# A change to a kernel

A Trainium2 kernel in Tile. Each change is traced through the code before it is run; then its result is given, and at the end why.

## The inputs

From the reference program:

~~~python
D_MODEL = 1024
BATCH = 1
SEQ = 512
DEPTH = 2
CTX_LEN = 256
GRID_W = 64
HEAD_DIM = 64
A_HEADS = 8
A_KV_HEADS = 2
A_WINDOW = 128
A_BLOCK = 128
B_HEADS = 8
NA_KH = 8
NA_KW = 16
NA_QCOLS = 16
NA_BAND = 32
C_HEADS = 4
C_DK = 128
C_DV = 128
D_HEADS = 4
D_DK = 64
D_DV = 128
D_GATE_RANK = 16
D_GATE_NORM = 16.0
CHUNK = 32
N_BRANCH = 4
D_FF = 4 * D_MODEL
ROPE_BASE = 10000.0
EPS = 1e-6
NEG_INF = -1e30
A_QW = A_HEADS * HEAD_DIM
A_KVW = A_KV_HEADS * HEAD_DIM
B_W = B_HEADS * HEAD_DIM
C_KW = C_HEADS * C_DK
C_VW = C_HEADS * C_DV
D_KW = D_HEADS * D_DK
D_VW = D_HEADS * D_DV
BRANCH_W = 512
IN_NAMES = ('a_q', 'a_k', 'a_v', 'b_q', 'b_k', 'b_v', 'c_q', 'c_f_fwd', 'c_f_bwd', 'c_i', 'c_g',
            'd_q', 'd_k', 'd_v', 'd_gk_fwd', 'd_gk_bwd', 'd_g', 'merge')
IN_SIZES = (A_QW, A_KVW, A_KVW, B_W, B_W, B_W, C_KW, C_KW, C_KW, C_VW, C_VW,
            D_KW, D_KW, D_VW, D_GATE_RANK, D_GATE_RANK, D_VW, N_BRANCH * D_MODEL)
IN_WIDTH = sum(IN_SIZES)
def setup_inputs(seed: int = 0) -> dict:
    key = jax.random.key(seed)
    ks = jax.random.split(key, 20)
    f32 = jnp.float32
    def nrm(k, shape, s):
        return jax.random.normal(k, shape, f32) * s
    return {
        'x': nrm(ks[0], (BATCH, SEQ, D_MODEL), 1.0),
        'c': nrm(ks[1], (BATCH, D_MODEL), 1.0),
        'ctx': nrm(ks[2], (BATCH, CTX_LEN, D_MODEL), 1.0),
        'c_ctx': nrm(ks[3], (D_MODEL,), 1.0),
        'w_mod': nrm(ks[4], (DEPTH, D_MODEL, 6 * D_MODEL), 0.5 * D_MODEL ** -0.5),
        'b_mod': nrm(ks[5], (DEPTH, 6 * D_MODEL), 0.02),
        'norm_gains': 1.0 + nrm(ks[6], (DEPTH, 4, D_MODEL), 0.1),
        'w_in': nrm(ks[7], (DEPTH, D_MODEL, IN_WIDTH), D_MODEL ** -0.5),
        'a_sink': nrm(ks[8], (DEPTH, A_HEADS), 0.5),
        'b_rel_bias': nrm(ks[9], (DEPTH, B_HEADS, 2 * NA_KH - 1, 2 * NA_KW - 1), 0.5),
        'c_lower_bounds': nrm(ks[10], (DEPTH, C_KW), 0.1),
        'c_norm': 1.0 + nrm(ks[11], (DEPTH, C_DV), 0.1),
        'd_gate_up': nrm(ks[12], (DEPTH, 2, D_GATE_RANK, D_KW), D_GATE_RANK ** -0.5),
        'd_gate_bias': nrm(ks[13], (DEPTH, 2, D_KW), 0.1),
        'd_norm': 1.0 + nrm(ks[14], (DEPTH, D_DV), 0.1),
        'w_branch': nrm(ks[15], (DEPTH, N_BRANCH, BRANCH_W, D_MODEL), BRANCH_W ** -0.5),
        'w_out': nrm(ks[16], (DEPTH, D_MODEL, D_MODEL), D_MODEL ** -0.5),
        'w_ff1': nrm(ks[17], (DEPTH, D_MODEL, D_FF), D_MODEL ** -0.5),
        'w_ff2': nrm(ks[18], (DEPTH, D_FF, D_MODEL), D_FF ** -0.5),
    }
def setup_inputs(seed=0):
    import zlib
    import numpy as np
    out = dict(_drawn_inputs(seed))
    spreads = {}
    factors = {'a_sink': 8.0, 'b_rel_bias': 4.307, 'c_lower_bounds': 8.0, 'd_gate_bias': 4.201}
    for name, (base, spread) in spreads.items():
        noise = np.random.default_rng([zlib.crc32(name.encode()), seed]).standard_normal(out[name].shape)
        drawn = base * np.exp(spread * noise) if base else spread * noise
        out[name] = __import__('jax').numpy.asarray(drawn.astype(out[name].dtype))
    for name, factor in factors.items():
        out[name] = (out[name] * factor).astype(out[name].dtype)
    return out
~~~

## The kernel

This version passes the check below. Parts that the changes do not touch are left out, as marked.

~~~python
from contextlib import ExitStack
import numpy as np
import concourse.bass as bass
import concourse.tile as tile
from concourse import mybir
F32 = mybir.dt.float32
F32R = mybir.dt.float32r
BF16 = mybir.dt.bfloat16
U8 = mybir.dt.uint8
AF = mybir.ActivationFunctionType
ALU = mybir.AluOpType
AX = mybir.AxisListType
D = 1024
NLAT = 512
NTOK = 768
# ... lines 16 to 19 left out
_SIZES = dict(a_q=512, a_k=128, a_v=128, b_q=512, b_k=512, b_v=512, c_q=512, c_ff=512, c_fb=512, c_i=512,
              c_g=512, d_q=256, d_k=256, d_v=512, gk_f=16, gk_b=16, d_g=512, merge=4096)
_OFF = {}
_o = 0
for _n, _s in _SIZES.items():
    _OFF[_n] = _o
    _o += _s
HALVES = ((0, 384), (384, 384))
LAT = ((0, 512),)
def run_all(gen):
# ... lines 30 to 36 stand in the diff
        self.pos = self.nsplit = self.ndma = self.freed = 0
        self.raw, self.parts = {}, {}
        self.pool_share = 0.0
        self.credit = 0.0
        self.extra = 0
        self.hold = False
    def dma(self):
        i = self.ndma
        if self.hold:
            t = self.b.u("wr")[:, :1024]
        else:
            t = self.b.w.tile([128, 1024], F32, tag="wr", name=f"wr{i}")
        self.b.nc.sync.dma_start(t, self.wp[i])
        self.raw[i] = t
        self.ndma += 1
    def split(self):
        i = self.nsplit
        nc = self.b.nc
        while self.ndma <= i:
            self.dma()
# ... lines 57 to 62 stand in the diff
        nc.scalar.activation(hi, raw, AF.Copy)
        self.credit += self.pool_share
        if self.credit >= 1.0:
            self.credit -= 1.0
            nc.gpsimd.tensor_tensor(lo, raw, hi.bitcast(F32), op=ALU.subtract)
        else:
            nc.vector.tensor_tensor(lo, raw, hi.bitcast(F32), op=ALU.subtract)
        self.parts[i] = (hi, lo)
        self.nsplit += 1
        while not self.hold and self.ndma < min(self.n, self.nsplit + self.NR):
            self.dma()
    def fill(self):
        while not self.hold and self.nsplit < self.n and self.nsplit - self.freed < self.NH:
            self.split()
# ... lines 77 to 81 left out
    def next(self, spec):
        i = self.pos
        self.specs.append(spec)
        self.pos += 1
        if self.nsplit <= i:
            self.split()
        self.fill()
        return self.parts.pop(i)
    def done(self, n=1):
        self.freed += n
class Builder:
# ... lines 93 to 96 left out
        self.side = []
        self.bank = 0
    def nm(self, s):
        self.uid += 1
        return f"{s}_{self.uid}"
    def u(self, name, dt=F32):
        return self.p.tile([128, 1536], dt, tag="u", name=self.nm(name))
    def v(self, name, dt=F32):
        return self.p.tile([128, 1024], dt, tag="v", name=self.nm(name))
    def small(self, shape, name, dt=F32):
        return self.sm.tile(shape, dt, tag="sm", name=self.nm(name))
    def t5(self, name):
        return self.p.tile([128, 512], F32, tag="t", name=self.nm(name))
    def psd(self, name="pd"):
        return self.pd.tile([128, 512], F32, tag="d", name=self.nm(name))
    def pss(self, name="ps"):
        return self.psS.tile([128, 1024], F32, tag="S", name=self.nm(name))
# ... lines 114 to 116 left out
        for _ in range(n):
# ... lines 118 to 123 left out
    def drain(self, left=0):
        while len(self.side) > left:
            run_all(self.side.pop(0))
# ... lines 127 to 129 left out
    def load(self, name, shape, src, after=None):
        t = self.cp.tile(shape, F32, name=name)
        if after is not None:
            self.nc.gpsimd.tensor_copy(t[(slice(None),) + (slice(0, 1),) * (len(shape) - 1)].rearrange(
                "p a b -> p (a b)") if len(shape) == 3 else t[:, 0:1], after)
        self.nc.gpsimd.dma_start(t, src)
        return t
    def consts_first(self):
        nc, a, cp = self.nc, self.a, self.cp
        self.ident = self.load("ident", [128, 128], a["ident"])
        self.ngT = self.load("ngT", [128, 4, 8], a["ngT"])
        self.bmod = self.load("bmod", [128, 2, 6, 8], a["bmod"])
        self.gbias = self.load("gbias", [128, 2, 4], a["gbias"])
        self.mhalf = cp.tile([128, 8], F32, name="mhalf")
        nc.gpsimd.memset(self.mhalf, -0.5)
        self.ones = cp.tile([128, 128], F32, name="ones")
        nc.gpsimd.memset(self.ones, 1.0)
    def consts(self):
        nc, a, cp, load = self.nc, self.a, self.cp, self.load
        after = self.mods[:, 1, 7, 0:1]
        self.gain = load("gain", [128, 4], a["gain"], after)
        lm = self.v("lmask")
        nc.gpsimd.tensor_copy(lm[:, 0:1], after)
        nc.gpsimd.dma_start(lm.rearrange("p (b t) -> p b t", b=8), a["lmask"])
# ... lines 154 to 161 stand in the diff
        self.amask = cp.tile([128, 256], BF16, name="amaskb")
        self.identb = cp.tile([128, 128], BF16, name="identb")
        nc.vector.tensor_copy(self.amask, am[:, :256])
        nc.vector.tensor_copy(self.identb, self.ident)
        lb = cp.tile([128, 6, 4], F32, name="lb")
        c0, c1 = self.clb[:, 0, :], self.clb[:, 1, :]
        nc.vector.tensor_tensor(lb[:, 0], c0, c1, op=ALU.max)
        nc.vector.tensor_tensor(lb[:, 1], c0, lb[:, 0], op=ALU.subtract)
        nc.vector.tensor_tensor(lb[:, 2], c1, lb[:, 0], op=ALU.subtract)
        nc.scalar.activation(lb[:, 1:3], lb[:, 1:3], AF.Exp)
        nc.vector.tensor_tensor(lb[:, 0], lb[:, 1], lb[:, 2], op=ALU.add)
        nc.vector.reciprocal(lb[:, 0], lb[:, 0])
        nc.vector.tensor_tensor(lb[:, 1], lb[:, 1], lb[:, 0], op=ALU.mult)
        nc.vector.tensor_tensor(lb[:, 2], lb[:, 2], lb[:, 0], op=ALU.mult)
        nc.vector.tensor_tensor(lb[:, 3], lb[:, 1], lb[:, 2], op=ALU.add)
        nc.vector.tensor_tensor(lb[:, 4], lb[:, 3], lb[:, 1], op=ALU.subtract)
# ... lines 178 to 183 left out
    def mod_end(self, l, g, nw, mods, k=slice(None)):
# ... lines 185 to 195 left out
        t = self.w.tile([128, 1024], F32, tag="wr", name=self.nm("wm"))
        self.nc.sync.dma_start(t, self.a["wmT"][l * 4 + (0, 1, None, 2, 3)[g], k])
        return t
    def mod_feature(self, groups, mods):
        nc = self.nc
        cb = [self.v("cb") for _ in range(max(n for _, _, n in groups))]
        for w, c in enumerate(cb):
            nc.sync.dma_start(c, self.cdram[w].partition_broadcast(128))
        junk = self.v("mj")
        jobs = [(l, g, nw, k) for l, g, nw in groups for k in range(8)]
        ts = [self.wmT(*jobs[0][:2], 0)]
        yield
        for i, (l, g, nw, k) in enumerate(jobs):
            if i + 1 < len(jobs):
                ts.append(self.wmT(*jobs[i + 1][:2], jobs[i + 1][3]))
            self.mod_dot(ts.pop(0), cb[:nw], mods[:, g, k], junk)
            if k == 7:
                self.mod_end(l, g, nw, mods)
            yield
    def mod_gate(self, l, g, nw, out):
        nc = self.nc
        acc = [self.v("macc") for _ in range(nw)]
# ... lines 218 to 223 left out
            t = self.w.tile([128, 1024], F32, tag="wr", name=self.nm("wm"))
# ... lines 225 to 235 left out
        for _ in range(4):
# ... lines 237 to 246 left out
    def start(self):
        nc, cp, a = self.nc, self.cp, self.a
# ... lines 249 to 270 left out
        src = self.x_src(0, 0)
# ... lines 272 to 298 left out
        def first(k):
# ... lines 300 to 308 left out
            hs = []
            for w, (t0, t1) in enumerate(((0, NLAT), (NLAT, NTOK))):
                h = self.t5("h0")[:, :t1 - t0]
                nc.scalar.activation(h, px[:, t0:t1], AF.Identity, scale=self.mods[:, 1, k, w:w + 1],
                                     bias=self.mods[:, 0, k, w:w + 1])
# ... lines 314 to 322 left out
    def rstd(self, ss, n, scale, eng=None):
# ... lines 324 to 328 left out
    def norm_h(self, x, t, hT, sc, sh, urgent):
# ... lines 330 to 332 left out
        nc.scalar.activation(xn, x, AF.Square, accum_out=ss[:, 0:1])
# ... lines 334 to 336 left out
        ps = self.pss("xT")
# ... lines 338 to 340 left out
        for k in range(8):
            if k % 2:
                nc.scalar.activation(h[:, k * 128:(k + 1) * 128], ps[:, k * 128:(k + 1) * 128], AF.Identity,
                                     scale=sc[:, k:k + 1], bias=sh[:, k:k + 1])
# ... lines 345 to 348 left out
        hi, lo = hT[0][:, :, t * 128:(t + 1) * 128], hT[1][:, :, t * 128:(t + 1) * 128]
        nc.scalar.activation(hi, h3, AF.Copy)
        (nc.vector if urgent else nc.gpsimd).tensor_tensor(lo, h3, hi.bitcast(F32), op=ALU.subtract)
        yield
    def new_hT(self):
        return (self.hp.tile([128, 8, NTOK], F32R, tag="hh", name=self.nm("hTh")),
                self.hp.tile([128, 8, NTOK], F32R, tag="hl", name=self.nm("hTl")))
    def mm3(self, ps, whi, wlo, hhi, hlo, nk, M, t0, n, brk=True):
        nc = self.nc
        tot = 3 * nk
        i = 0
        for w, h in ((whi, hlo), (wlo, hhi), (whi, hhi)):
            for k in range(nk):
                nc.tensor.matmul(ps[:M, :n], w(k)[:, :M], h(k, t0, n), start=(i == 0), stop=(i == tot - 1))
                i += 1
                if brk and i == tot // 2:
                    yield
    def proj(self, l, *items):
        W = self.W
        hh, hl = self.hT
        ws = {}
        for r in range(max(len(it[1]) for it in items)):
            for i, (cols, halves, evac, M) in enumerate(items):
                if r >= len(halves):
                    continue
                if r == 0:
                    ws[i] = [w.rearrange("p (k c) -> p k c", k=8) for w in W.next(("in", l, tuple(cols)))]
                hi3, lo3 = ws[i]
                t0, n = halves[r]
                ps = self.psd()
                yield from self.mm3(ps, lambda k: hi3[:, k], lambda k: lo3[:, k],
                                    lambda k, t, m: hh[:, k, t:t + m], lambda k, t, m: hl[:, k, t:t + m], 8, M, t0, n)
                evac(ps, t0, n)
                if r == len(halves) - 1:
                    W.done()
                yield
    def proj_first(self, l, *items):
        nc, W = self.nc, self.W
        hh, hl = self.hT
        W.hold, W.pool_share = True, 0.5
        ws = [[w.rearrange("p (k c) -> p k c", k=8) for w in W.next(("in", l, tuple(it[0])))] for it in items]
        ps2 = self.pss("pd2")
        ps = [self.psd(), self.psd(), self.psd(), ps2[:, :512], ps2[:, 512:], self.psq()]
        jobs = [(i, t0, n) for i, it in enumerate(items) for t0, n in it[1]]
        self.first(0)
        for k in range(8):
            if k < 7:
                self.first(k + 1)
            for (i, t0, n), p in zip(jobs, ps):
                M = items[i][3]
# ... lines 399 to 402 left out
        for (i, t0, n), p in zip(jobs, ps):
            items[i][2](p, t0, n)
        W.done(len(items))
        W.hold, W.pool_share = False, 1.0
        yield
    def ev_copy(self, dst, scale=1.0):
        def f(ps, t0, n):
            self.nc.scalar.activation(dst[:, t0:t0 + n], ps[:, :n], AF.Copy, scale=scale)
        return f
    def ev_silu(self, dst):
        def f(ps, t0, n):
            self.nc.scalar.activation(dst[:, t0:t0 + n], ps[:, :n], AF.Sigmoid)
            self.nc.vector.tensor_tensor(dst[:, t0:t0 + n], dst[:, t0:t0 + n], ps[:, :n], op=ALU.mult)
        return f
    def ev_perm(self, dst, scale=1.0):
        def f(ps, t0, n):
            nl = min(n, NLAT - t0)
            o = dst[:, :NLAT].rearrange("p (c r) -> p r c", r=8)[:, t0 // 64:(t0 + nl) // 64, :]
            self.nc.scalar.activation(o, ps[:, :nl].rearrange("p (r c) -> p r c", c=64), AF.Copy, scale=scale)
            if nl < n:
                self.nc.scalar.activation(dst[:, NLAT:NLAT + n - nl], ps[:, nl:n], AF.Copy, scale=scale)
        return f
# ... lines 425 to 434 left out
    def rec(self, l, R, ys):
# ... lines 436 to 439 left out
        QP = self.u("QP")
# ... lines 441 to 454 left out
        for lev in range(8):
# ... lines 456 to 473 left out
            if lev:
                qa, ka = self.comb_ap(QP, b, 0, nout), self.comb_ap(KR, b, 0, 6)
# ... lines 476 to 479 left out
                src = pt[:, :2 * pn].rearrange("p (x m e) -> p x m e", x=2, e=2)
# ... lines 481 to 515 left out
        for hh, (r0, dk, zs) in enumerate(heads):
            ps = self.pss("o")
            rows = slice(r0, r0 + dk)
# ... lines 519 to 546 left out
    def halves(self, l, ctx):
        return HALVES if (l == 0 or ctx) else LAT
    def cols(self, name, c0, n=128):
        o = _OFF[name] + c0
        return range(o, o + n)
    def d_gates(self, l, first):
        nc = self.nc
        z = self.u("zgk")
        gup = z[:, NTOK:NTOK + 256]
        nc.sync.dma_start(gup[:48], self.a["gup"][l])
        cols = list(self.cols("gk_f", 0, 16)) + [-1] * 16 + list(self.cols("gk_b", 0, 16)) + [-1] * 80
        def ev(ps, t0, n):
            nc.scalar.activation(z[:48, t0:t0 + n], ps[:48, :n], AF.Copy)
        yield from (self.proj if l else self.proj_first)(l, (cols, HALVES, ev, 48), *first)
        self.dF = [self.u(f"F{p}") for p in range(2)]
        self.side.append(self.d_decays(l, z, self.dF))
    def d_decays(self, l, z, Fs):
# ... lines 564 to 566 left out
        for p in range(2):
            for x in range(2):
                j = 1 - x
                for t0, n in HALVES:
# ... lines 571 to 573 left out
                    nc.scalar.activation(Fs[p][:, x * NTOK + t0:x * NTOK + t0 + n], ps[:, :n], AF.Identity,
                                         bias=self.gbias[:, l, j * 2 + p:j * 2 + p + 1])
# ... lines 576 to 583 left out
        for p in range(2):
            nc.scalar.activation(Fs[p], Fs[p], AF.Exp, scale=1.0 / 16)
        yield
    def d_pair(self, l, p, ys):
        nc = self.nc
        KR, qk = self.u("KR"), self.u("qk")
        q, ksum = qk[:, :NTOK], qk[:, NTOK:]
        zs = [self.u(f"zs{i}") for i in range(2)]
        def ev_k(ps, t0, n):
            nc.scalar.activation(KR[:, t0:t0 + n], ps[:, :n], AF.Copy)
            nc.vector.tensor_copy(KR[:, NTOK + t0:NTOK + t0 + n], KR[:, t0:t0 + n])
            nc.scalar.activation(ksum[:, t0:t0 + n], ps[:, :n], AF.Copy, scale=2.0)
        few = self.halves(l, False)
        if l:
            few = ((0, 256), (256, 256))
        items = [(self.cols("d_k", p * 128), HALVES, ev_k, 128),
                 (self.cols("d_q", p * 128), few, self.ev_copy(q, 0.125), 128)]
# ... lines 601 to 612 stand in the diff
                                     self.ev_silu(zs[i][:, NTOK:]), 128))
        R = dict(KR=KR, F=self.dF[p], q=q, ksum=ksum, heads=[(0, 64, zs[0]), (64, 64, zs[1])],
                 gain=self.gain[:, l * 2 + 1:l * 2 + 2])
        self.side.append(self.rec(l, R, ys))
    def c_head(self, l, h, ys):
        nc = self.nc
        KR, F, qk, zs = self.u("KR"), self.u("F"), self.u("qk"), self.u("zs")
        q, ksum = qk[:, :NTOK], qk[:, NTOK:]
        lb, om = self.lb[:, h:h + 1], self.omlb[:, h:h + 1]
        def ev_f(fx, kx):
            def f(ps, t0, n):
                fd = F[:, fx * NTOK + t0:fx * NTOK + t0 + n]
                kd = KR[:, kx * NTOK + t0:kx * NTOK + t0 + n]
                nc.scalar.activation(fd, ps[:, :n], AF.Sigmoid)
                nc.scalar.activation(kd, ps[:, :n], AF.Sigmoid, scale=-1.0)
                if l:
                    nc.vector.tensor_scalar(fd, fd, om, lb, op0=ALU.mult, op1=ALU.add)
                    nc.vector.tensor_scalar(kd, kd, om, None, op0=ALU.mult)
            return f
        yield from self.proj(l, (self.cols("c_ff", h * 128), HALVES, ev_f(1, 0), 128))
        yield from self.proj(l, (self.cols("c_fb", h * 128), HALVES, ev_f(0, 1), 128))
        nq = NTOK if l == 0 else NLAT
        nc.gpsimd.tensor_tensor(ksum[:, :nq], KR[:, :nq], KR[:, NTOK:NTOK + nq], op=ALU.add)
        yield from self.proj(l, (self.cols("c_i", h * 128), HALVES, self.ev_copy(zs), 128))
        yield from self.proj(l, (self.cols("c_q", h * 128), self.halves(l, False), self.ev_silu(q), 128))
# ... lines 638 to 663 stand in the diff
        for j in range(nb):
            nc.tensor.transpose(pt[:, j * 128:(j + 1) * 128], P[:, j * 128:(j + 1) * 128], self.ident)
        PTs = self.v("PT")
        h = (nb // 2) * 128
# ... lines 668 to 674 stand in the diff
            nc.tensor.transpose(ps[:, t * 128:(t + 1) * 128], v[:, t * 128:(t + 1) * 128], self.ident)
        nc.scalar.activation(v, ps[:, :NTOK], AF.Copy)
        yield
        units = []
        for i in range(4):
            for h in range(8):
                units.append((i, h))
        if l == 0:
# ... lines 683 to 721 stand in the diff
            state[(i, h)] = (self.softmax_tail(P, len(kb), None), kb)
        def pv(i, h):
            PTs, kb = state.pop((i, h))
            g = h // 4
            if h == 0:
                blocks[i][2] = self.psq("aO")
            O = blocks[i][2]
            for j, kk in enumerate(kb):
                nc.tensor.matmul(O[:, h * 64:(h + 1) * 64], PTs[:, j * 128:(j + 1) * 128],
                                 v[:, kk * 128 + g * 64:kk * 128 + g * 64 + 64], start=(j == 0), stop=(j == len(kb) - 1))
            if h == 7:
                fin(i)
        def fin(i):
            nm, ls, O = blocks.pop(i)
# ... lines 736 to 742 stand in the diff
                                    es[:, :, None].to_broadcast([128, 8, 64]), op=ALU.mult)
            done.append((i, y))
        def out(i, y):
            pt = self.pss("ayT")
            for kb in range(4):
                nc.tensor.transpose(pt[:, kb * 128:(kb + 1) * 128], y[:, kb * 128:(kb + 1) * 128], self.ident)
            for kb in range(4):
                nc.scalar.activation(ys[kb][:, i * 128:(i + 1) * 128], pt[:, kb * 128:(kb + 1) * 128], AF.Copy)
        done = []
        n = len(units)
        for s in range(n + 2):
            if s < n:
                qk(*units[s])
# ... lines 756 to 758 left out
            if done:
                out(*done.pop(0))
            if 0 <= s - 2 < n:
                pv(*units[s - 2])
            yield
        if done:
            out(*done.pop(0))
        yield
# ... lines 767 to 779 stand in the diff
        V = self.u("bV")
        for c0, cnt in ((0, 5), (5, 4)):
            ps = self.pss("bvT")
            for i in range(cnt):
                o = self.VOFF[c0 + i]
                nc.tensor.transpose(ps[:, i * 128:(i + 1) * 128], z[:, o:o + 128], self.ident)
            nc.scalar.activation(V[:, c0 * 128:(c0 + cnt) * 128], ps[:, :cnt * 128], AF.Copy)
        yield
        nm = self.small([128, 12], "bnm")
        ls = self.small([128, 12], "bl")
        nm3, ls3 = (t.rearrange("p (j h) -> p j h", h=2) for t in (nm, ls))
        units = [(h, jj) for jj in range(3 if l == 0 else 2) for h in range(2)]
# ... lines 792 to 813 stand in the diff
            v3 = ps.rearrange("p (i c) -> p i c", i=2)[:, :, :w]
            nc.vector.tensor_reduce(nm3[:, 2 * jj:2 * jj + 2, h], v3, op=ALU.max, axis=AX.X, negate=True)
            for i in range(2):
                j = 2 * jj + i
                nc.scalar.activation(P[:, i * w:(i + 1) * w], v3[:, i, :], AF.Exp, bias=nm3[:, j, h:h + 1],
                                     accum_out=ls3[:, j, h:h + 1])
            st[(h, jj)] = (P, w // 128)
        def tr(h, jj):
            P, nb = st[(h, jj)]
            st[(h, jj)] = (self.softmax_tail(P, 2 * nb, None), nb)
        def pv(h, jj):
            PTs, nb = st.pop((h, jj))
            if h == 0:
                O[jj] = self.psq("bO")
            for i in range(2):
                j = 2 * jj + i
# ... lines 830 to 857 left out
        done = []
        n = len(units)
        for s in range(n + 2):
# ... lines 861 to 865 left out
            if done:
                out(*done.pop(0))
# ... lines 868 to 870 left out
        if done:
            out(*done.pop(0))
        yield
    def split_y(self, ys, n, scale=None):
        nc = self.nc
        out = []
        for y in ys:
            t = self.u("ysp", F32R)
            nc.scalar.activation(t[:, :n], y[:, :n], AF.Copy)
# ... lines 880 to 924 stand in the diff
            c += rate
            while c >= 1:
                self.step()
                c -= 1
    def layer(self, l):
        nc, W = self.nc, self.W
        ntile = 6 if l == 0 else 4
        n = ntile * 128
        yd = [self.u("yd") for _ in range(2)]
        yd = [yd[i // 2][:, (i % 2) * NTOK:(i % 2 + 1) * NTOK] for i in range(4)]
        W.pool_share = 0.0
        self.go(self.d_pair(l, 0, yd[0:2]), 1)
        W.pool_share = 0.5
        self.go(self.d_pair(l, 1, yd[2:4]), 1)
        yc = None
        for h in range(4):
            if h % 2 == 0:
                t = self.u("yc")
                yc = (yc or []) + [t[:, :NTOK], t[:, NTOK:]]
            self.go(self.c_head(l, h, yc[h:h + 1]), 1)
        while len(self.side) > 1:
            self.step()
# ... lines 947 to 969 stand in the diff
        def last(i):
            t = self.u("accsp", F32R)
            nc.scalar.activation(t[:, :n], acc[i][:, :n], AF.Copy, scale=0.5)
            nc.vector.scalar_tensor_tensor(t[:, NTOK:NTOK + n], acc[i][:, :n], 0.5, t[:, :n].bitcast(F32),
# ... lines 974 to 984 stand in the diff
            return [a["x"][t * 128:(t + 1) * 128, :] for t in range(4)] + \
                   [a["ctx"][t * 128:(t + 1) * 128, :] for t in range(2)]
        t_ = self.xdram[l * 2 + stage - 1]
        return [t_[t * 128:(t + 1) * 128, :] for t in range(6)]
    def w_out(self, l, accsp, ntile, G):
        nc, W = self.nc, self.W
        src = self.x_src(l, 0)
        dst = self.x_src(l, 1)
        y0 = [self.u("y0") for _ in range((ntile + 2) // 3)]
        ss = self.small([128, 12], "wss")
        hT = None
        for half in range(2):
            ws = []
            for i in range(4):
                ws.append(W.next(("out", l, half, 2 * i)))
            ws = [(hi.rearrange("p (k c) -> p k c", k=2), lo.rearrange("p (k c) -> p k c", k=2)) for hi, lo in ws]
# ... lines 1001 to 1030 left out
        self.drain()
# ... lines 1032 to 1046 left out
    def ff1(self, l, pieces, halves):
        nc, W = self.nc, self.W
        hh, hl = self.hT
        ws, gts = {}, {}
        for t0, m in halves:
# ... lines 1052 to 1068 left out
    def mlp(self, l, ntile):
        nc, W = self.nc, self.W
        nw = 2 if l == 0 else 1
        y2 = [self.u("y2") for _ in range(ntile)]
        NB = FF // 128
        src, dst = self.x_src(l, 1), (self.x_src(1, 0) if l == 0 else None)
        ss = self.small([128, 12], "mss")
        G = []
        groups = [(2 * i, 2) for i in range(NB // 2 - 2)] + [(NB - 4, 4)]
        gts = {}
        def up(lo, n, halves=self.halves(l, False)):
# ... lines 1080 to 1083 left out
        def down(lo, n, first, last):
# ... lines 1085 to 1089 left out
            for t in range(ntile):
# ... lines 1091 to 1104 left out
                else:
# ... lines 1106 to 1109 left out
                    for h in range(2):
                        c = slice(h * 512, (h + 1) * 512)
                        nc.vector.tensor_tensor(d[:, c], d[:, c], ps[:, c], op=ALU.add)
                        nc.scalar.activation(xt[:, 1024:], d[:, c], AF.Square,
                                             accum_out=ss[:, 2 * t + h:2 * t + h + 1])
# ... lines 1115 to 1130 left out
        for i, (lo, n) in enumerate(groups):
            last = i == len(groups) - 1
            if not last and i:
                self.go(up(*groups[i + 1]), 0.45)
            if last:
                self.drain()
                run_all(down(lo, n, False, True))
            else:
                self.go(down(lo, n, i == 0, False), 0.45)
        self.drain()
    def build(self):
        tc, nc, a = self.tc, self.nc, self.a
        with ExitStack() as es:
            def pool(name, bufs, **kw):
                return es.enter_context(tc.tile_pool(name=name, bufs=bufs, **kw))
            PS = dict(space=bass.MemoryType.PSUM)
            self.pd = pool("pd", 3, **PS)
            self.psS = pool("psS", 2, **PS)
# ... lines 1149 to 1159 stand in the diff
            self.cdram = dr.tile([2, D], F32, name="cdram")
            self.start()
            for l in range(DEPTH):
                self.layer(l)
            assert self.W.pos == self.W.n, (self.W.pos, self.W.n)
class Pools:
    def __init__(self, es, tc, bufs):
        self.pools = {k: es.enter_context(tc.tile_pool(name="p" + k, bufs=n)) for k, n in bufs.items()}
    def tile(self, shape, dt, tag, name):
        return self.pools[tag].tile(shape, dt, tag=tag, name=name)
def _pack(specs, inp):
# ... lines 1171 to 1173 left out
    for i, s in enumerate(specs):
        kind, l = s[0], s[1]
        if kind == "in":
            cols = s[2]
            dst = out[i].reshape(128, 8, 128)
# ... lines 1179 to 1201 left out
def _consts():
# ... lines 1203 to 1217 left out
    ar = ((tok // 64).astype(f)[:, None] * inv).astype(f)
# ... lines 1219 to 1221 left out
    rope = np.stack([np.concatenate([cos, cos], 0), np.concatenate([sin, sin], 0)], 1)
# ... lines 1223 to 1292 left out
~~~

## The check

Each version is built for the chip and then run in the instruction-level simulator with its race detector on. The run must end, and the outputs must be finite and agree with the reference within bounds. A version can fail by a data race, a semaphore race, a deadlock, NaN or inf, wrong values, a read of memory that it has not written, or a refusal by the build. The simulator fills memory that was never written with NaN and refuses most reads of bytes that still belong to an earlier tile. Tile gives a tile its slot at its first write; tiles of one tag take their slots in the order in which the code first writes them, while other ready work may be reordered; a deadlock over slots is found when the kernel is built.

## Change 1, to the kernel above

~~~diff
--- before.py
+++ after.py
@@ -30,7 +30,7 @@
     for _ in gen:
         pass
 class Weights:
-    NR, NH = 2, 4
+    NR, NH = 2, 3
     def __init__(self, b, wp, n):
         self.b, self.wp, self.n = b, wp, n
         self.specs = []
@@ -57,6 +57,8 @@
         raw = self.raw.pop(i)
         if self.extra < 0:
             hi, lo = self.b.v("wh", F32R), self.b.v("wl", F32R)
+        elif self.NH == 4 and (i - self.base) % 4 == 3:
+            hi, lo = self.b.u("wh", F32R)[:, :1024], self.b.u("wl", F32R)[:, :1024]
         else:
             hi = self.b.w.tile([128, 1024], F32R, tag="wh", name=f"wh{i}")
             lo = self.b.w.tile([128, 1024], F32R, tag="wl", name=f"wl{i}")
@@ -154,8 +156,9 @@
         self.lmask = cp.tile([128, 8, 128], U8, name="lmask8")
         nc.vector.tensor_copy(self.lmask, lm.rearrange("p (b t) -> p b t", b=8))
         self.clb = load("clb", [128, 2, 4], a["clb"], after)
-        self.rope = load("rope", [128, 2, 512], a["rope"], after)
         self.sink = load("sink", [128, 2, 8], a["sink"].partition_broadcast(128), after)
+        self.nsink = cp.tile([128, 2, 8], F32, name="nsink")
+        nc.gpsimd.tensor_scalar(self.nsink, self.sink, -1.0, None, op0=ALU.mult)
         am = self.t5("amask")
         nc.gpsimd.tensor_copy(am[:, 0:1], after)
         nc.gpsimd.dma_start(am[:, :256], a["amask"])
@@ -601,12 +604,10 @@
         for i in range(2):
             items.append((self.cols("d_v", (2 * p + i) * 128), HALVES, self.ev_copy(zs[i]), 128))
         if p == 0:
-            m = 3 if l else 2
-            yield from self.d_gates(l, items[:m])
+            yield from self.d_gates(l, items[:2])
         else:
-            m = 3
-            yield from self.proj(l, *items[:m])
-        for it in items[m:]:
+            yield from self.proj(l, *items[:2])
+        for it in items[2:]:
             yield from self.proj(l, it)
         for i in range(2):
             yield from self.proj(l, (self.cols("d_g", (2 * p + i) * 128), self.halves(l, False),
@@ -638,26 +639,41 @@
         yield from self.proj(l, (self.cols("c_g", h * 128), self.halves(l, False), self.ev_silu(zs[:, NTOK:]), 128))
         R = dict(KR=KR, F=F, q=q, ksum=ksum, heads=[(0, 128, zs)], gain=self.gain[:, l * 2:l * 2 + 1])
         self.side.append(self.rec(l, R, ys))
-    def rope_block(self, z):
+    def rope_block(self, z, rope):
         nc = self.nc
         t = self.t5("rs")
         nc.vector.stream_shuffle(t, z[:, :NLAT], [(i + 16) % 32 for i in range(32)])
-        nc.gpsimd.tensor_tensor(t, t, self.rope[:, 1], op=ALU.mult)
-        nc.vector.tensor_tensor(z[:, :NLAT], z[:, :NLAT], self.rope[:, 0], op=ALU.mult)
+        nc.gpsimd.tensor_tensor(t, t, rope[:, 512:], op=ALU.mult)
+        nc.vector.tensor_tensor(z[:, :NLAT], z[:, :NLAT], rope[:, :512], op=ALU.mult)
         nc.vector.tensor_tensor(z[:, :NLAT], z[:, :NLAT], t, op=ALU.add)
+    def dup(self, src, kh, kl, h, sl, dst=None):
+        nc = self.nc
+        rows = slice(64 * h, 64 * h + 64)
+        for r in (h, 1 - h):
+            nc.scalar.activation(kh[64 * r:64 * r + 64, sl] if dst is None else dst(kh, r), src[rows], AF.Copy)
+        hi = kh[rows, sl] if dst is None else dst(kh, h)
+        for r in (h, 1 - h):
+            nc.vector.tensor_tensor(kl[64 * r:64 * r + 64, sl] if dst is None else dst(kl, r), src[rows],
+                                    hi.bitcast(F32), op=ALU.subtract)
     def a_proj(self, l, ys):
-        kv = self.u("akv")
-        k, v = kv[:, :NTOK], kv[:, NTOK:]
-        qs = [self.u("aq") for _ in range(2)]
-        q = [qs[i // 2][:, (i % 2) * NTOK:(i % 2 + 1) * NTOK] for i in range(4)]
+        nc = self.nc
+        rope = self.v("rope")
+        nc.sync.dma_start(rope, self.a["rope"])
+        kh, kl = self.u("akh", F32R), self.u("akl", F32R)
+        v = self.u("av")[:, :NTOK]
+        qs = [self.u("aq").rearrange("p (i t) -> p i t", i=2) for _ in range(2)]
+        k = self.v("ak")[:, :NTOK]
         yield from self.proj(l, (self.cols("a_k", 0), HALVES, self.ev_copy(k), 128))
-        self.rope_block(k)
+        self.rope_block(k, rope)
+        for g in range(2):
+            self.dup(k, kh, kl, g, slice(g * NTOK, (g + 1) * NTOK))
         yield from self.proj(l, (self.cols("a_v", 0), HALVES, self.ev_copy(v), 128))
         for i in range(4):
             cols = list(self.cols("a_q", i * 64, 64)) + list(self.cols("a_q", (i + 4) * 64, 64))
-            yield from self.proj(l, (cols, self.halves(l, False), self.ev_copy(q[i], 0.125), 128))
-            self.rope_block(q[i])
-        self.side.append(self.a_att(l, q, k, v, ys))
+            q = qs[i // 2][:, i % 2]
+            yield from self.proj(l, (cols, self.halves(l, False), self.ev_copy(q, 0.125), 128))
+            self.rope_block(q, rope)
+        self.side.append(self.a_att(l, qs, kh, kl, v, ys))
     def softmax_tail(self, P, nb, ev):
         nc = self.nc
         pt = self.pss("pT")
@@ -668,7 +684,7 @@
         nc.vector.tensor_copy(PTs[:, :h], pt[:, :h])
         nc.scalar.activation(PTs[:, h:nb * 128], pt[:, h:nb * 128], AF.Copy)
         return PTs
-    def a_att(self, l, q, k, v, ys):
+    def a_att(self, l, qs, kh, kl, v, ys):
         nc = self.nc
         ps = self.pss("avT")
         for t in range(6):
@@ -683,39 +699,59 @@
             for i in (4, 5):
                 for h in range(0, 8):
                     units.append((i, h))
-        state = {}
-        blocks = {}
+        state, blocks, stacks = {}, {}, {}
+        def stack(i, g):
+            S = self.p.tile([128, 512], F32R, tag="t", name=self.nm("aq"))
+            a, b = slice(64 * g, 64 * g + 64), slice(64 - 64 * g, 128 - 64 * g)
+            c = slice(i * 128, (i + 1) * 128)
+            for x in range(2):
+                S3 = S[:, x * 256:(x + 1) * 256].rearrange("p (i t) -> p i t", i=2)
+                nc.scalar.activation(S3[a], qs[x][a, :, c], AF.Copy)
+                nc.gpsimd.tensor_tensor(S3[b], qs[x][a, :, c], S3[a].bitcast(F32), op=ALU.subtract)
+            stacks[(i, g)] = S
         def qk(i, h):
-            g, rows = h // 4, slice(64 * (h // 4), 64 * (h // 4) + 64)
-            qa = q[h % 4][rows, i * 128:(i + 1) * 128]
+            g = h // 4
+            if h % 4 == 0:
+                stack(i, g)
+            qa = stacks[(i, g)][:, (h % 4) * 128:(h % 4 + 1) * 128]
             ps = self.pss("aS")
+            if h == 0:
+                blocks[i] = [self.small([128, 8], "anegm"), self.small([128, 16], "al"), None]
+            nm, ls, _ = blocks[i]
+            ctx = slice(g * NTOK + NLAT, (g + 1) * NTOK)
             if i >= 4:
-                nc.tensor.matmul(ps[:, :256], qa, k[rows, NLAT:NTOK], start=True, stop=True)
+                parts = [(ctx, 0, [])]
                 kb = [4, 5]
             else:
                 a, b = max(i - 1, 0), min(i + 1, 3)
                 kb = list(range(a, b + 1)) + [4, 5]
-                o = 0
-                for j, kk in enumerate(kb):
-                    side = None
-                    if kk == i - 1:
-                        side = 0
-                    elif kk == i + 1 and kk < 4:
-                        side = 1
-                    c = slice(j * 128, (j + 1) * 128)
-                    nc.tensor.matmul(ps[:, c], qa, k[rows, kk * 128:(kk + 1) * 128], start=True, stop=side is None)
-                    if side is not None:
-                        nc.tensor.matmul(ps[:, c], self.identb, self.amask[:, side * 128:(side + 1) * 128],
-                                         start=False, stop=True)
+                edges = [((kk - a) * 128, s_) for s_, kk in ((0, i - 1), (1, i + 1)) if 0 <= kk < 4]
+                parts = [(slice(g * NTOK + a * 128, g * NTOK + (b + 1) * 128), 0, edges), (ctx, 512, [])]
+            for sl, o, edges in parts:
+                n = sl.stop - sl.start
+                nc.tensor.matmul(ps[:, o:o + n], qa, kl[:, sl], start=True, stop=False)
+                for e, s_ in edges:
+                    nc.tensor.matmul(ps[:, o + e:o + e + 128], self.identb, self.amask[:, s_ * 128:(s_ + 1) * 128],
+                                     start=False, stop=False)
+                nc.tensor.matmul(ps[:, o:o + n], qa, kh[:, sl], start=False, stop=True)
             n = len(kb) * 128
-            if h == 0:
-                blocks[i] = [self.small([128, 8], "anegm"), self.small([128, 8], "al"), None]
-            nm, ls, _ = blocks[i]
-            nc.vector.tensor_reduce(nm[:, h:h + 1], ps[:, :n], op=ALU.max, axis=AX.X)
-            nc.vector.tensor_scalar(nm[:, h:h + 1], nm[:, h:h + 1], self.sink[:, l, h:h + 1], -1.0,
-                                    op0=ALU.max, op1=ALU.mult)
             P = self.v("aP")
-            nc.scalar.activation(P[:, :n], ps[:, :n], AF.Exp, bias=nm[:, h:h + 1], accum_out=ls[:, h:h + 1])
+            hs, sk = slice(h, h + 1), self.nsink[:, l, h:h + 1]
+            if n == 640:
+                views = [(ps[:, :384], P[:, :384]), (ps[:, 512:768], P[:, 384:640])]
+                r = self.small([128, 2], "ar")
+                for x, (sv, _) in enumerate(views):
+                    nc.vector.tensor_reduce(r[:, x:x + 1], sv, op=ALU.max, axis=AX.X, negate=True)
+                nc.vector.scalar_tensor_tensor(nm[:, hs], r[:, 0:1], sk, r[:, 1:2], op0=ALU.min, op1=ALU.min)
+            else:
+                w = n // 2 if n == 256 else 512
+                sv = ps[:, :256] if n == 256 else ps.rearrange("p (x c) -> p x c", x=2)[:, :, :256]
+                pv_ = P[:, :n] if n == 256 else P[:, :n].rearrange("p (x c) -> p x c", x=2)
+                views = [(sv, pv_)]
+                nc.vector.tensor_reduce(nm[:, hs], sv, op=ALU.max, axis=AX.X if n == 256 else AX.XY, negate=True)
+                nc.vector.tensor_scalar(nm[:, hs], nm[:, hs], sk, None, op0=ALU.min)
+            for x, (sv, pv_) in enumerate(views):
+                nc.scalar.activation(pv_, sv, AF.Exp, bias=nm[:, hs], accum_out=ls[:, 8 * x + h:8 * x + h + 1])
             state[(i, h)] = (P, kb)
         def tr(i, h):
             P, kb = state[(i, h)]
@@ -736,7 +772,8 @@
             es = self.small([128, 8], "aes")
             nc.vector.tensor_tensor(es, nm, self.sink[:, l], op=ALU.add)
             nc.scalar.activation(es, es, AF.Exp)
-            nc.vector.tensor_tensor(es, es, ls, op=ALU.add)
+            for x in range(2 if i in (1, 2) else 1):
+                nc.vector.tensor_tensor(es, es, ls[:, 8 * x:8 * x + 8], op=ALU.add)
             nc.vector.reciprocal(es, es)
             y = self.t5("ay")
             nc.vector.tensor_tensor(y.rearrange("p (h d) -> p h d", h=8), O.rearrange("p (h d) -> p h d", h=8),
@@ -767,13 +804,34 @@
     VOFF = (0, 64, 128, 192, 256, 320, 384, 512, 640)
     WIN = (0, 64, 192, 256)
     def b_proj(self, l, p, ys):
-        qk, zv = self.u("bqk"), self.u("bzv")
-        q, k, z = qk[:, :NTOK], qk[:, NTOK:], zv[:, :NTOK]
+        nc = self.nc
+        z = self.u("bzv")[:, :NTOK]
+        kh, kl, S = self.u("bkh", F32R), self.u("bkl", F32R), self.u("bq", F32R)
+        def split(f):
+            def ev(ps, t0, n):
+                nl = min(n, NLAT - t0)
+                def lat(t, h, r):
+                    d = t[64 * r:64 * r + 64, h * NTOK:h * NTOK + NLAT].rearrange("p (c r) -> p r c", r=8)
+                    return d[:, t0 // 64:(t0 + nl) // 64, :]
+                f(ps[:, :nl].rearrange("p (r c) -> p r c", c=64), lat)
+                if nl < n:
+                    f(ps[:, nl:n], lambda t, h, r: t[64 * r:64 * r + 64, h * NTOK + NLAT:(h + 1) * NTOK])
+            return ev
+        def ev_k(src, dst):
+            for h in range(2):
+                self.dup(src, kh, kl, h, None, lambda t, r: dst(t, h, r))
+        def ev_q(src, dst):
+            for h in range(2):
+                rows = slice(64 * h, 64 * h + 64)
+                hi = dst(S, h, h)
+                nc.scalar.activation(hi, src[rows], AF.Copy, scale=0.125)
+                nc.vector.scalar_tensor_tensor(dst(S, h, 1 - h), src[rows], 0.125, hi.bitcast(F32),
+                                               op0=ALU.mult, op1=ALU.subtract)
         yield from self.proj(l, (self.cols("b_v", p * 128), HALVES, self.ev_perm(z), 128))
-        yield from self.proj(l, (self.cols("b_k", p * 128), HALVES, self.ev_perm(k), 128))
-        yield from self.proj(l, (self.cols("b_q", p * 128), self.halves(l, False), self.ev_perm(q, 0.125), 128))
-        self.side.append(self.b_att(l, p, q, k, z, ys[p]))
-    def b_att(self, l, p, q, k, z, y):
+        yield from self.proj(l, (self.cols("b_k", p * 128), HALVES, split(ev_k), 128))
+        yield from self.proj(l, (self.cols("b_q", p * 128), self.halves(l, False), split(ev_q), 128))
+        self.side.append(self.b_att(l, p, S, kh, kl, z, ys[p]))
+    def b_att(self, l, p, S, kh, kl, z, y):
         nc = self.nc
         tab = self.u("btab")
         nc.sync.dma_start(tab.rearrange("p (h c) -> p h c", h=2), self.a["btab"][l, p])
@@ -792,22 +850,20 @@
         st = {}
         O = {}
         def qk(h, jj):
-            rows = slice(64 * h, 64 * h + 64)
+            o = h * NTOK
             ps = self.pss("bS")
             P = self.v("bP")
-            if jj == 2:
-                w = 256
-                for i in range(2):
-                    nc.tensor.matmul(ps[:, i * 512:i * 512 + 256], q[rows, NLAT + i * 128:NLAT + (i + 1) * 128],
-                                     k[rows, NLAT:NTOK], start=True, stop=True)
-            else:
-                w = 512
-                for i in range(2):
-                    j = 2 * jj + i
-                    qa = q[rows, j * 128:(j + 1) * 128]
-                    nc.tensor.matmul(ps[:, i * 512:i * 512 + 256], qa, k[rows, self.WIN[j]:self.WIN[j] + 256],
-                                     start=True, stop=True)
-                    nc.tensor.matmul(ps[:, i * 512 + 256:i * 512 + 512], qa, k[rows, NLAT:NTOK], start=True, stop=True)
+            ctx = slice(o + NLAT, o + NTOK)
+            w = 256 if jj == 2 else 512
+            for i in range(2):
+                j = 2 * jj + i
+                qa = S[:, o + j * 128:o + (j + 1) * 128]
+                keys = [ctx] if jj == 2 else [slice(o + self.WIN[j], o + self.WIN[j] + 256), ctx]
+                for x, sl in enumerate(keys):
+                    c = slice(i * 512 + x * 256, i * 512 + x * 256 + 256)
+                    nc.tensor.matmul(ps[:, c], qa, kl[:, sl], start=True, stop=False)
+                    nc.tensor.matmul(ps[:, c], qa, kh[:, sl], start=False, stop=True)
+            if jj < 2:
                 loc = ps.rearrange("p (i c) -> p i c", i=2)[:, :, :256]
                 tb = tab[:, h * NTOK + jj * 256:h * NTOK + jj * 256 + 512].rearrange("p (i c) -> p i c", i=2)
                 nc.vector.tensor_tensor(loc, loc, tb, op=ALU.add)
@@ -880,45 +936,50 @@
             nc.vector.tensor_tensor(t[:, NTOK:NTOK + n], y[:, :n], t[:, :n].bitcast(F32), op=ALU.subtract)
             out.append(t)
         return out
-    def merge(self, l, j, ys, acc, n_range, brs, last=None):
+    def gate(self, l, j, n, dst):
         nc, W = self.nc, self.W
         hh, hl = self.hT
-        for n in n_range:
-            gh, gl = W.next(("in", l, tuple(self.cols("merge", j * D + n * 128))))
-            gh, gl = (w.rearrange("p (k c) -> p k c", k=8) for w in (gh, gl))
-            if n % 2 == 0:
-                brs["w"] = None
+        gh, gl = W.next(("in", l, tuple(self.cols("merge", j * D + n * 128))))
+        gh, gl = (w.rearrange("p (k c) -> p k c", k=8) for w in (gh, gl))
+        for i, (t0, m) in enumerate(self.halves(l, False)):
+            ps = self.psd()
+            yield from self.mm3(ps, lambda k: gh[:, k], lambda k: gl[:, k],
+                                lambda k, t, c: hh[:, k, t:t + c], lambda k, t, c: hl[:, k, t:t + c], 8, 128, t0, m)
+            nc.scalar.activation(dst(i, t0, m), ps[:, :m], AF.Tanh, scale=0.5)
+            yield
+        W.done()
+    def branch(self, l, j, n, ys, acc, tiles, brs, last):
+        nc, W = self.nc, self.W
+        e = n % 2
+        if e == 0:
+            bh, bl = W.next(("br", l, j, n))
+            brs["w"] = tuple(w.rearrange("p (n k c) -> p n k c", n=2, k=4) for w in (bh, bl))
+        bh, bl = brs["w"]
+        for (t0, m), t in zip(self.halves(l, False), tiles):
+            ps = self.psd()
+            yield from self.mm3(ps, lambda k: bh[:, e, k], lambda k: bl[:, e, k],
+                                lambda k, t_, c: ys[k][:, t_:t_ + c],
+                                lambda k, t_, c: ys[k][:, NTOK + t_:NTOK + t_ + c], 4, 128, t0, m, brk=False)
+            a = acc[n][:, t0:t0 + m]
+            if j == 3:
+                nc.vector.scalar_tensor_tensor(a, t[:, :m], 1.0, ps[:, :m], op0=ALU.add, op1=ALU.mult)
+            else:
+                nc.vector.scalar_tensor_tensor(t[:, :m], t[:, :m], 1.0, ps[:, :m], op0=ALU.add, op1=ALU.mult)
+                nc.gpsimd.tensor_tensor(a, a, t[:, :m], op=ALU.add)
+            yield
+        if e == 1:
+            W.done()
+        if last is not None:
+            last(n)
+    def merge(self, l, j, ys, acc):
+        brs = {}
+        for n in range(8):
             tiles = []
-            for t0, m in self.halves(l, False):
-                ps = self.psd()
-                yield from self.mm3(ps, lambda k: gh[:, k], lambda k: gl[:, k],
-                                    lambda k, t, c: hh[:, k, t:t + c], lambda k, t, c: hl[:, k, t:t + c], 8, 128, t0, m)
-                t = self.t5("gate")
-                nc.scalar.activation(t[:, :m], ps[:, :m], AF.Tanh, scale=0.5)
-                tiles.append(t)
-                yield
-            W.done()
-            if n % 2 == 0:
-                bh, bl = W.next(("br", l, j, n))
-                brs["w"] = tuple(w.rearrange("p (n k c) -> p n k c", n=2, k=4) for w in (bh, bl))
-            bh, bl = brs["w"]
-            e = n % 2
-            for (t0, m), t in zip(self.halves(l, False), tiles):
-                ps = self.psd()
-                yield from self.mm3(ps, lambda k: bh[:, e, k], lambda k: bl[:, e, k],
-                                    lambda k, t_, c: ys[k][:, t_:t_ + c],
-                                    lambda k, t_, c: ys[k][:, NTOK + t_:NTOK + t_ + c], 4, 128, t0, m, brk=False)
-                a = acc[n][:, t0:t0 + m]
-                if j == 3:
-                    nc.vector.scalar_tensor_tensor(a, t[:, :m], 1.0, ps[:, :m], op0=ALU.add, op1=ALU.mult)
-                else:
-                    nc.vector.scalar_tensor_tensor(t[:, :m], t[:, :m], 1.0, ps[:, :m], op0=ALU.add, op1=ALU.mult)
-                    nc.gpsimd.tensor_tensor(a, a, t[:, :m], op=ALU.add)
-                yield
-            if e == 1:
-                W.done()
-            if last is not None:
-                last(n)
+            def dst(i, t0, m):
+                tiles.append(self.t5("gate"))
+                return tiles[-1][:, :m]
+            yield from self.gate(l, j, n, dst)
+            yield from self.branch(l, j, n, ys, acc, tiles, brs, None)
     def go(self, gen, rate=1):
         c = 0.0
         for _ in gen:
@@ -947,23 +1008,27 @@
         ysd = self.split_y(yd, n)
         accs = [self.u("acc") for _ in range(4)]
         acc = [accs[i // 2][:, (i % 2) * NTOK:(i % 2 + 1) * NTOK] for i in range(8)]
-        nw = 2 if l == 0 else 1
-        if l == 0:
-            self.side.append(self.mod_feature([(0, 3, 2), (0, 4, 2)], self.mods))
-        self.go(self.merge(l, 3, ysd, acc, range(8), {}), 1)
+        self.go(self.merge(l, 3, ysd, acc), 1)
         self.drain()
         ya = [self.u("ya") for _ in range(2)]
         ya = [ya[i // 2][:, (i % 2) * NTOK:(i % 2 + 1) * NTOK] for i in range(4)]
         self.go(self.a_proj(l, ya), 1)
         ysc = self.split_y(yc, n)
-        self.go(self.merge(l, 2, ysc, acc, range(8), {}), 2)
+        self.go(self.merge(l, 2, ysc, acc), 2)
+        self.drain()
+        ysa = self.split_y(ya, n)
+        if l == 0:
+            self.side.append(self.mod_feature([(0, 3, 2), (0, 4, 2)], self.mods))
+        self.go(self.merge(l, 0, ysa, acc), 1)
         self.drain()
         yb = [self.u("yb") for _ in range(2)]
         yb = [yb[i // 2][:, (i % 2) * NTOK:(i % 2 + 1) * NTOK] for i in range(4)]
-        ysa = self.split_y(ya, n)
         for p in range(4):
-            self.go(self.b_proj(l, p, yb), 1)
-            self.go(self.merge(l, 0, ysa, acc, range(2 * p, 2 * p + 2), {}), 1)
+            self.go(self.b_proj(l, p, yb), 2)
+        gates = [self.u("gates") for _ in range(4)]
+        gates = [gates[i // 2][:, (i % 2) * NTOK:(i % 2 + 1) * NTOK] for i in range(8)]
+        for i in range(8):
+            self.go(self.gate(l, 1, i, lambda x, t0, m: gates[i][:, t0:t0 + m]), 1)
         self.drain()
         ysb = self.split_y(yb, n)
         accsp = []
@@ -974,11 +1039,16 @@
                                            op0=ALU.mult, op1=ALU.subtract)
             accsp.append(t)
         G = []
-        self.side.append(self.mod_gate(l, 2, nw, G))
-        self.go(self.merge(l, 1, ysb, acc, range(8), {}, last), 1)
+        self.side.append(self.mod_gate(l, 2, 2 if l == 0 else 1, G))
+        brs = {}
+        for i in range(8):
+            tiles = [gates[i][:, t0:t0 + m] for t0, m in self.halves(l, False)]
+            self.go(self.branch(l, 1, i, ysb, acc, tiles, brs, last), 1)
         self.drain()
+        W.NH, W.base = 4, W.pos
         self.w_out(l, accsp, ntile, G)
         self.mlp(l, ntile)
+        W.NH = 3
     def x_src(self, l, stage):
         a = self.a
         if l == 0 and stage == 0:
@@ -1149,11 +1219,11 @@
             self.pq = pool("pq", 1, **PS)
             self.cp = pool("cp", 1)
             self.hp = pool("hp", 1)
-            self.w = Pools(es, tc, dict(wr=4, wh=4, wl=4))
+            self.w = Pools(es, tc, dict(wr=4, wh=3, wl=3))
             self.sm = pool("sm", 16)
             dr = pool("dr", 1, space=bass.MemoryType.DRAM)
             self.xdram = [dr.tile([NTOK, D], F32, name=f"xd{i}") for i in range(3)]
-            self.p = Pools(es, tc, dict(u=13, v=4, t=4))
+            self.p = Pools(es, tc, dict(u=15, v=4, t=4))
             self.W = Weights(self, a["wp"], self.np_pieces)
             self.mods = self.cp.tile([128, 6, 8, 2], F32, name="mods0")
             self.mods1 = self.cp.tile([128, 6, 8, 2], F32, name="mods1")
~~~

### Trace

1. The hunks, in order.
- `NH` becomes 3. Every fourth piece after `base` takes two `u` tiles when `NH == 4`.
- The `rope` constant goes and `nsink` [128,2,8] comes.
- `d_pair` and `d_gates` take two items first.
- `rope_block` gets its table as an argument, and `dup` is new.
- `a_proj` holds `rope` and `ak` in `v`, and `akh`, `akl`, `av` and two `aq` in `u`.
- `a_att` uses stacks in tag `t`, [hi; lo] over 128 partitions, and two-bank scores.
- `b_proj` and `b_att` get the same split form.
- `merge` is cut into `gate` and `branch`, and `layer` is reordered with four `gates` tiles.
- The pools become `wh`/`wl` 3 and `u` 15.

2. Weight slots. Can any caller hold more than three pieces while `NH` is 3? `proj_first` takes gk plus `items[:2]`, so three pieces. Its jobs are 3 x 2 = 6, and the `ps` list has six entries. `proj` takes at most three in layer 1. In `merge` the live pieces are the `br` piece, the gate piece and one prefetch. `fill` stops at `nsplit - freed < self.NH`. Three slots suffice.

3. `w_out` holds four pieces. At `W.NH, W.base = 4, W.pos`, every earlier piece is done, so at most base..base+2 were split, all into `wh`/`wl`. Piece base+3 goes to `u`. Any window of four consecutive pieces holds at most three `w` pieces and one `u` piece. Piece base+7 is split only after `freed` passes base+3, given releases in order; some of the `mlp` lines are left out. After `W.NH = 3` a leftover `u` piece may reach layer 1 with at most three others, and later pieces go to `w` within a window of three. `self.base` is read only when `NH == 4`, after it is set. No missing name.

4. `u` slots around attention A. After `a_proj`: acc 4, yc 2, `akh`, `akl`, `av` and `aq` x2 make 11. `ya` has no slot until its first write, in `out`. The last tile of `split_y(yc)` meets acc 4 + one yc + 5 + 4 = 14. Then yc is freed, leaving 13, and `ya` brings 15. That fits exactly.

5. `u` slots in the B phase. While `b_att` p runs beside `b_proj` p+1: acc 4, yb 2, then `kh`, `kl`, `S`, `tab`, `V` = 5 once `z` has been transposed, then four new tiles. Total 15. The new `kh` is first written after five yields of `b_proj`, which is ten side steps at rate 2, so `z` is long read. With the gates: 4 + 2 + 5 + 4 = 15 at worst. `split_y(yb)` meets acc 4, gates 4, yb 2 and ysb 4 = 14.

6. Branch phase: ysb 4, acc 4, gates 4 and `ngb` 1 = 13. At i=1, two `accsp` make at most 15, then one acc and one gates tile are free. At i=7: 4 + 1 + 1 + 8 = 14, or at most 15 while `ngb` is held. In `w_out` and `mlp` the two extra slots match the two taken by the `u` weight piece.

7. Tags `t` and `v`. A `merge` holds two gate tiles, `a_att` one stack and one `ay`: four. A new stack is written at `h % 4 == 0`, after the previous stack's last `qk` read. `ay` comes at s = (i+1, 1) and leaves at s = (i+1, 2), where no stack is made. `rope` and `ak` live after a `drain()`. `mod_feature` takes three `v` tiles beside `merge` 0, which takes none.

8. Scores for A. For i=1, `a=0, b=2`: 384 columns at 0 in one bank, ctx at 512 in the next. Order: `kl` start, masks at columns 0 and 256, `kh` stop. The Trainium skill's PSUM page has the first flag clear only that bank and quadrants, so the ctx group's start leaves the first alone. For i=0 and i=3 both parts are 256 wide, so the `[:, :, :256]` view covers them. In the ctx blocks only `ps[:, :256]` is read. No unwritten column is read.

9. Algebra. S holds [qhi; qlo], and both halves of `kh` are khi, so S·kh = q·khi and S·kl = q·klo, whose sum is q·k. For g=1 the hi and lo halves of S swap places, and K is the same in both halves. In B, `S` and the keys use `h * NTOK` alike. At t0=384, `nl` = 128, and the 256 context columns go to NLAT. Layer 1 leaves the context queries of `S` and `aq` unwritten, and no layer 1 unit reads them.

10. Softmax. `r` holds negated maxima, and min with `nsink` gives -max(all, sink). `ls` column 8+h is written only for n == 640, i in (1, 2), and the sum reads it for exactly those. `nsink` is written on GpSimd from `sink` before use.

11. B banks: group x=0 is complete before x=1 starts in the same bank, so clearing the bits costs nothing.

12. Operand rules. `dup` in B has one PSUM input (`src`) and one SBUF input. All two-SBUF-input operations start both inputs in the same quadrant. The GpSimd subtract in `stack` writes 64 partitions away from its inputs, touching only SBUF; the Trainium skill does not say that this is refused. `nc.sync.dma_start(rope, self.a["rope"])` gives a [128,1024] destination to what was loaded as [128,2,512]. The element count and order agree, but whether the builder compares ranks is not printed.

13. Space in bytes per partition: `u` 92160, `v` 16384, `t` 8192, `wr` 16384, `wh`+`wl` 24576, hT 49152, `sm` about 1024, visible constants about 4450. That is about 212320 against about 208 KiB. Against the old code: +12288 - 8192 - 4096 + 64 = +64. `sm` at 48 and 64 bytes pads to the same 64. The old version fit, so only a remainder under 64 would refuse it.

14. Late binding: `lambda x, t0, m: gates[i]...` is consumed inside its own loop turn. `mods` groups 3 and 4 are finished by the `drain()` after `merge` 0, before their use.

15. Weighing. No race, slot cycle or wrong term follows from the printed lines. What remains is a build refusal: the `rope` DMA's rank, the shifted GpSimd write, or the tight space. The riskiest new access is the `u` allocation at exactly 15, closed by `ya` having no slot before its first write. A pass is the likelier forecast.

Verdict before the run: it passes the check (chance of passing: 70 in 100).

### Result

The version passed the check.

## Why change 1 passed

A near version deadlocked:

~~~text
DeadlockException: Deadlock detected!
Tile wh102_10340 (needed by I-10342, InstActivation from kernel.py::65) is waiting for a slot of tag 'wh' of pool 'pwh' (bufs=3); all of that tag's slots are held by wh100_10249, wh101_10334, wh99_10175.
Tile wr106_10518 (needed by I-10519, InstDMACopy from kernel.py::49) is waiting for a slot of tag 'wr' of pool 'pwr' (bufs=4); all of that tag's slots are held by wr102_10253, wr103_10338, wr104_10344, wr105_10512.
Tile pd_1144_10427 (needed by I-10428, InstMatmult from kernel.py::1079) is waiting for a slot of tag 'd' of pool 'pd' (bufs=3); all of that tag's slots are held by pd_1141_10346, pd_1142_10373, pd_1143_10400.
[cut]
~~~

From that version to this one:

~~~diff
--- before.py
+++ after.py
@@ -58,5 +58,5 @@
         if self.extra < 0:
             hi, lo = self.b.v("wh", F32R), self.b.v("wl", F32R)
-        elif self.NH == 4 and i % 4 == 3:
+        elif self.NH == 4 and (i - self.base) % 4 == 3:
             hi, lo = self.b.u("wh", F32R)[:, :1024], self.b.u("wl", F32R)[:, :1024]
         else:
@@ -1046,5 +1046,5 @@
             self.go(self.branch(l, 1, i, ysb, acc, tiles, brs, last), 1)
         self.drain()
-        W.NH = 4
+        W.NH, W.base = 4, W.pos
         self.w_out(l, accsp, ntile, G)
         self.mlp(l, ntile)
~~~

The place most likely to break is `w_out`. It takes four weight pieces before using any, while `wh` and `wl` now have three slots each. Two lines save it: `W.NH, W.base = 4, W.pos`, set after every earlier piece is done, and `(i - self.base) % 4 == 3`, which sends the fourth piece to two `u` tiles.

Counting the `W.next` calls of layer 0: `d_pair` 7 + 6, `c_head` 20, three merges 36, `a_proj` 6, `b_proj` 12, gates 8, branches 4. That is 99, so `w_out` starts at piece 99 and needs 99 to 102. Here (102 - 99) % 4 = 3, so 102 goes to `u`.

The near version tested `i % 4 == 3`. Piece 99 meets that, but the message shows `wh99_10175` in pool `pwh`, which the code gives it only while `NH` is not 4, so it was prefetched while `NH` was 3. Pieces 100, 101 and 102 leave remainders 0, 1 and 2. The message agrees: `wh102_10340` waits while `wh99_10175`, `wh100_10249` and `wh101_10334` hold all three slots. The rule comes from the code's counts and from the message: four pieces held together need a slot each. The other two tags in the message are likely knock-on waits.

On a chip. No chip run of this version is shown, and a pass in the simulator leaves that open.

The trace in hindsight. Step 3 decided the outcome: with `base` taken at `W.pos`, "Piece base+3 goes to `u`", and any four consecutive pieces then hold at most three `w` pieces. It left `base` symbolic; the count gives 99. Step 15 named the `u` tag at 15 slots as the riskiest access, while the near version's first reported wait is in `wh`.

The result settles the doubts of steps 12 and 13 for the check: the `rope` DMA, the shifted GpSimd write and the space were accepted. Step 3's release order rested on left-out `w_out` and `mlp` lines, as did step 6's matching of the extra slots. The claim in step 13 that 48 and 64 bytes both pad to 64 holds if SBUF tiles are padded to 32 bytes per partition, a rule that step 13 does not state.

To carry over. When a change shrinks a weight pool and diverts every fourth piece elsewhere, count the pieces up to the consumer that holds four, and check that the diverted index is one not already prefetched under the old setting.
